# A change to a kernel

A Trainium2 kernel in Tile. Each change is traced through the code before it is run; then its result is given, and at the end why.

## The inputs

From the reference program:

~~~python
D_MODEL = 1024
BATCH = 1
SEQ = 256
DEPTH = 2
HEAD_DIM = 64
RET_HEADS = 4
FOX_HEADS = 4
RWKV_HEADS = 4
RET_W = RET_HEADS * HEAD_DIM
FOX_W = FOX_HEADS * HEAD_DIM
RWKV_W = RWKV_HEADS * HEAD_DIM
RET_CHUNK = 128
FOX_BLOCK = 128
ROPE_BASE = 10000.0
DECAY_LORA = 64
AAA_LORA = 64
GATE_LORA = 128
N_BRANCH = 3
D_FF = -(-(8 * D_MODEL) // (3 * 256)) * 256
NORM_EPS = 1e-6
RET_GN_EPS = 1e-5
RWKV_GN_EPS = 64e-5
RET_COLS = 4 * RET_W
FOX_COLS = 3 * FOX_W + FOX_HEADS
RWKV_COLS = 3 * RWKV_W + DECAY_LORA + AAA_LORA + GATE_LORA
GATE_COLS = N_BRANCH * D_MODEL
IN_COLS = RET_COLS + FOX_COLS + RWKV_COLS + GATE_COLS
kernel_name = "hybrid_retention_fox_rwkv7_gated_block"
_drawn_inputs = setup_inputs
def setup_inputs(seed: int = 0) -> dict:
    key = jax.random.key(seed)
    ks = jax.random.split(key, 32)
    f32 = jnp.float32
    nrm = lambda k, shape, s: (jax.random.normal(k, shape, f32) * s)
    L, D = DEPTH, D_MODEL
    return {
        "x": nrm(ks[0], (BATCH, SEQ, D), 1.0),
        "mix_norm": 1.0 + nrm(ks[1], (L, D), 0.02),
        "w_in": nrm(ks[2], (L, D, IN_COLS), D ** -0.5),
        "ret_gn": 1.0 + nrm(ks[3], (L, RET_W), 0.02),
        "fox_q_norm": 1.0 + nrm(ks[4], (L, HEAD_DIM), 0.02),
        "fox_k_norm": 1.0 + nrm(ks[5], (L, HEAD_DIM), 0.02),
        "fox_f_bias": 2.0 + nrm(ks[6], (L, FOX_HEADS), 0.5),
        "rwkv_mu": jax.random.uniform(ks[7], (L, RWKV_COLS), f32),
        "rwkv_w0": nrm(ks[8], (L, RWKV_W), 0.5),
        "rwkv_w2": nrm(ks[9], (L, DECAY_LORA, RWKV_W), 0.1),
        "rwkv_a0": nrm(ks[10], (L, RWKV_W), 0.1),
        "rwkv_a2": nrm(ks[11], (L, AAA_LORA, RWKV_W), 0.1),
        "rwkv_g2": nrm(ks[12], (L, GATE_LORA, RWKV_W), GATE_LORA ** -0.5),
        "rwkv_k_k": 0.85 + nrm(ks[13], (L, RWKV_W), 0.02),
        "rwkv_k_a": 1.0 + nrm(ks[14], (L, RWKV_W), 0.02),
        "rwkv_r_k": nrm(ks[15], (L, RWKV_W), 0.1),
        "rwkv_gn": 1.0 + nrm(ks[16], (L, RWKV_W), 0.02),
        "p_ret": nrm(ks[17], (L, RET_W, D), RET_W ** -0.5),
        "p_fox": nrm(ks[18], (L, FOX_W, D), FOX_W ** -0.5),
        "p_rwkv": nrm(ks[19], (L, RWKV_W, D), RWKV_W ** -0.5),
        "w_out": nrm(ks[20], (L, D, D), D ** -0.5),
        "ffn_norm": 1.0 + nrm(ks[21], (L, D), 0.02),
        "w_gate_up": nrm(ks[22], (L, D, 2 * D_FF), D ** -0.5),
        "w_down": nrm(ks[23], (L, D_FF, D), D_FF ** -0.5),
    }
def setup_inputs(seed=0):
    import zlib
    import numpy as np
    out = dict(_drawn_inputs(seed))
    spreads = {}
    factors = {'ret_gn': 6.434,
     'fox_q_norm': 8.0,
     'fox_k_norm': 8.0,
     'rwkv_k_k': 64.0,
     'rwkv_k_a': 5.611,
     'rwkv_gn': 6.255,
     'ffn_norm': 4.565}
    for name, (base, spread) in spreads.items():
        noise = np.random.default_rng([zlib.crc32(name.encode()), seed]).standard_normal(out[name].shape)
        drawn = base * np.exp(spread * noise) if base else spread * noise
        out[name] = __import__('jax').numpy.asarray(drawn.astype(out[name].dtype))
    for name, factor in factors.items():
        out[name] = (out[name] * factor).astype(out[name].dtype)
    return out
~~~

## The kernel

This version passes the check below. Parts that the changes do not touch are left out, as marked.

~~~python
from contextlib import ExitStack
import numpy as np
import concourse.bass as bass
import concourse.tile as tile
from concourse import mybir
F32 = mybir.dt.float32
F32R = mybir.dt.float32r
AF = mybir.ActivationFunctionType
ALU = mybir.AluOpType
AX = mybir.AxisListType
P = 128
T = 256
DM = 1024
KT = DM // P
DEPTH = 2
HD = 64
DFF = 2816
FT = DFF // P
C = 32
NC = T // C
NEG = 1e30
HALF_EXP = -0.5 * float(np.exp(-0.5))
def _consts():
    p = np.arange(P)
    f = np.float32
    d = {}
    d["ident"] = np.eye(P, dtype=f)
    d["bones"] = (p[:, None] // HD == p[None, :] // HD).astype(f)
    d["sel"] = (p[:, None] // HD == np.arange(2)[None, :]).astype(f)
    t = np.arange(T)
    d["tri"] = np.stack([(p[:, None] + P * s) <= t[None, :] for s in range(2)], 1).astype(f)
    half = HD // 2
    inv = (10000.0 ** (-np.arange(half, dtype=f) / half)).astype(f)
    ang = (t.astype(f)[None, :] * inv[p % half][:, None]).astype(f)
    d["cos"] = np.cos(ang).astype(f)
    d["sin"] = (np.sin(ang) * np.where(p % HD < half, -1.0, 1.0)[:, None]).astype(f)
    lg = np.log1p(-np.exp2(-5.0 - np.arange(4, dtype=np.float64)))
    dist = t[None, None, :] - p[:, None, None]
    m = np.where(dist >= 0, np.exp(lg[None, :, None] * np.maximum(dist, 0)), 0.0) * HD ** -0.5
    d["retmask"] = m.astype(f)
    causal = np.where(p[None, :] <= p[:, None], 0.0, NEG)
    d["foxmask"] = np.concatenate([np.zeros((P, P)), causal], 1).astype(f)
    d["tinit"] = ((p[:, None, None] // 32) * 8 + np.arange(8)[None, :, None] == np.arange(C)[None, None, :]).astype(f)
    d["smask"] = np.broadcast_to((np.arange(2 * T) % C != 0).astype(f), (P, 2 * T))
    s = p % C
    tt = np.arange(C)
    d["gmask"] = np.concatenate([s[:, None] <= tt[None, :], s[:, None] < tt[None, :]], 1).astype(f)
    krow = (p // C) % 2 == 1
    d["keye"] = ((s[:, None] == tt[None, :]) & krow[:, None]).astype(f)
    d["vrow"] = (krow[:, None] / 64.0).astype(f)
    cols = [1e-6, 1e-6 * 0.5, 1e-5 * 0.5, 64e-5 * 0.5, 1.0, 10 * np.log(2.0), 0.0]
    d["cc"] = np.broadcast_to(np.array(cols, f)[None, :], (P, len(cols)))
    return {k: np.ascontiguousarray(v.reshape(P, -1), dtype=f) for k, v in d.items()}
CONSTS = _consts()
C_SHAPE = {"tri": (2, T), "retmask": (4, T), "tinit": (8, C), "smask": (2, T)}
FETCHED = ("retmask", "cos", "sin", "tinit", "smask")
C_ORDER = [k for k in CONSTS if k not in FETCHED] + list(FETCHED)
C_OFF = {}
_o = 0
for _k in C_ORDER:
    C_OFF[_k] = (_o, CONSTS[_k].shape[1])
    _o += CONSTS[_k].shape[1]
    if _k == C_ORDER[-len(FETCHED) - 1]:
        C_RES = _o
C_TOT = _o
PARAMS = [("mixg", 8), ("ffng", 8), ("mu", 8), ("w0", 2), ("a0", 2), ("kk", 2), ("ka", 2), ("rk", 2),
          ("rgn", 2), ("retgn", 2), ("fq", 1), ("fk", 1), ("fb", 4), ("w2a2", 256), ("g2", 256)]
P_OFF = {}
# ... lines 69 to 72 left out
P_TOT = _o
P_RES = P_OFF["w2a2"][0]
N_IN = 9
def pack_inputs(inp, depth=DEPTH):
    f = {k: np.asarray(v) for k, v in inp.items()}
    out = {}
    def fm(a, n):
        return a.reshape(n, P).T
# ... lines 81 to 83 left out
    for l in range(depth):
        fb = np.broadcast_to(f["fox_f_bias"][l][None, :], (P, 4))
        cols = {
# ... lines 87 to 90 left out
            "fq": np.tile(f["fox_q_norm"][l], 2)[:, None], "fk": np.tile(f["fox_k_norm"][l], 2)[:, None],
            "fb": fb, "w2a2": np.concatenate([f["rwkv_w2"][l], f["rwkv_a2"][l]], 0), "g2": f["rwkv_g2"][l],
        }
        pr.append(np.concatenate([cols[k] for k, _ in PARAMS], 1))
    out["par"] = np.ascontiguousarray(np.stack(pr))
    def tiles(w, cols, nk):
        return w[:, cols].reshape(nk, P, -1, P).transpose(1, 2, 0, 3)
    R, F, W, G = 0, 1024, 1024 + 772, 1024 + 772 + 1024
# ... lines 99 to 113 left out
    pp, wo, wg, wd = [], [], [], []
# ... lines 115 to 127 left out
class Kernel:
    def __init__(self, ctx, tc, d, depth=DEPTH, debug=None):
# ... lines 130 to 133 left out
        self.cp = e(tc.tile_pool(name="cp", bufs=1))
        self.raw = e(tc.tile_pool(name="raw", bufs=2))
        self.spl = e(tc.tile_pool(name="spl", bufs=4))
        self.xp = e(tc.tile_pool(name="xp", bufs=4))
        self.ps = e(tc.tile_pool(name="ps", bufs=4, space=bass.MemoryType.PSUM))
        self.dr = e(tc.tile_pool(name="dr", bufs=1, space=bass.MemoryType.DRAM))
        self.uid = 0
        self.xt = []
        for j in range(4):
            t = self.xp.tile([P, 2, T], F32, tag="x", bufs=5, name=f"x0_{j}")
            nc.sync.dma_start(t, d["xt"][:, 2 * j:2 * j + 2, :])
            self.xt.append(t)
        self.par = []
        for l in range(depth):
            t = self.cp.tile([P, P_RES], F32, name=f"par{l}")
            nc.sync.dma_start(t, d["par"][l, :, 0:P_RES])
            self.par.append(t)
        con = self.cp.tile([P, C_RES], F32, name="con")
# ... lines 152 to 162 left out
    def dc(self, k):
        o, n = C_OFF[k]
        v = self.d["const"][:, o:o + n]
        return v.rearrange("p (a b) -> p a b", a=C_SHAPE[k][0]) if k in C_SHAPE else v
    def prm(self, l, k, i=0, n=1):
        o, w = P_OFF[k]
        return self.par[l][:, o + i:o + i + n]
    def nm(self, s):
        self.uid += 1
        return f"{s}_{self.uid}"
    def blocks(self, src, n, width=P, per=8):
        nc = self.nc
        raw = self.raw.tile([P, 2080], F32, tag="raw", name=self.nm("raw"))
        nc.sync.dma_start(raw[:, :n * width], src)
        got = []
        for s in range(0, n, per):
            m = min(per, n - s)
            r = raw[:, s * width:(s + m) * width]
            hi = self.spl.tile([P, 1040], F32R, tag="whi", name=self.nm("whi"))
            lo = self.spl.tile([P, 1040], F32R, tag="wlo", name=self.nm("wlo"))
# ... lines 183 to 187 left out
    def mm3(self, out, w, x, first, last):
        nc = self.nc
        (wh, wl), (xh, xl) = w, x
        nc.tensor.matmul(out, wh, xh, start=first, stop=False)
        nc.tensor.matmul(out, wh, xl, start=False, stop=False)
        nc.tensor.matmul(out, wl, xh, start=False, stop=last)
    def gemm_pair(self, src, xs):
        ps = self.ps.tile([P, 2, T], F32, tag="mm", name=self.nm("mm"))
        n = len(xs)
        w = []
        for o in range(0, 2 * n, 16):
            m = min(16, 2 * n - o)
            w += self.blocks(src[:, o * P:(o + m) * P], m)
        for m in range(2):
            for k in range(n):
                self.mm3(ps[:, m, :], w[m * n + k], xs[k], k == 0, k == n - 1)
        return ps
    def rsqrt(self, pool, tag, ss, scale, eps_half, shape, bufs=None):
        nc = self.nc
        z = pool.tile(shape, F32, tag=tag, bufs=bufs, name=self.nm("z"))
        y = pool.tile(shape, F32, tag=tag, bufs=bufs, name=self.nm("y"))
        u = pool.tile(shape, F32, tag=tag, bufs=bufs, name=self.nm("u"))
        nc.vector.tensor_scalar(out=z, in0=ss, scalar1=0.5 * scale, scalar2=eps_half, op0=ALU.mult, op1=ALU.add)
        nc.scalar.activation(y, z, AF.Ln, scale=2.0)
        nc.scalar.activation(y, y, AF.Exp, scale=-0.5)
        nc.scalar.activation(u, y, AF.Square)
        nc.vector.scalar_tensor_tensor(out=u, in0=u, scalar=-1.0, in1=z, op0=ALU.mult, op1=ALU.mult)
        nc.vector.scalar_tensor_tensor(out=y, in0=u, scalar=1.5, in1=y, op0=ALU.add, op1=ALU.mult)
        return y
    def split(self, pool, src, shape, tags, scale=None):
        nc = self.nc
        hi = pool.tile(shape, F32R, tag=tags[0], name=self.nm("hi"))
        lo = pool.tile(shape, F32R, tag=tags[1], name=self.nm("lo"))
        hf = hi.bitcast(F32)
        if scale is None:
            nc.scalar.copy(hi, src)
            nc.vector.tensor_tensor(out=lo, in0=src, in1=hf, op=ALU.subtract)
        else:
            nc.scalar.activation(hi, src, AF.Copy, scale=scale)
            nc.vector.scalar_tensor_tensor(out=lo, in0=src, scalar=scale, in1=hf, op0=ALU.mult, op1=ALU.subtract)
        return hi, lo
    def norm(self, l, gname, natural):
        nc = self.nc
        xs = []
        acc = self.xp.tile([P, 2, T], F32, tag="acc", bufs=1, name=self.nm("acc"))
        for j in range(4):
            x = self.xt[j]
            hi = self.xp.tile([P, 2, T], F32R, tag="xh", name=self.nm("xh"))
            lo = self.xp.tile([P, 2, T], F32R, tag="xl", name=self.nm("xl"))
# ... lines 237 to 244 left out
            else:
                sq = self.xp.tile([P, 2, T], F32, tag="sq", bufs=1, name=self.nm("sq"))
                nc.scalar.activation(sq, x, AF.Square)
                nc.vector.tensor_tensor(out=acc, in0=acc, in1=sq, op=ALU.add)
        tot = self.xp.tile([P, T], F32, tag="tot", bufs=1, name=self.nm("tot"))
        nc.vector.tensor_tensor(out=tot, in0=acc[:, 0, :], in1=acc[:, 1, :], op=ALU.add)
        pss = self.ps.tile([P, T], F32, tag="mm", name=self.nm("pss"))
        nc.tensor.matmul(pss, self.c["tri"][:, 0, P:], tot, start=True, stop=True)
        rstd = self.rsqrt(self.xp, "rs", pss, 1.0 / DM, 0.5e-6, [P, T], 3)
        rn = None
        if natural:
            pn = self.ps.tile([P, 2], F32, tag="mm", name=self.nm("pn"))
            for t in range(2):
                nc.tensor.matmul(pn[:, t:t + 1], tot[:, t * P:(t + 1) * P], self.c["tri"][:, 0, P:P + 1], start=True, stop=True)
            rn = self.rsqrt(self.xp, "rn", pn, 1.0 / DM, 0.5e-6, [P, 2])
        return xs, rstd, rn
    def mm3n(self, out, x, w, s, first, last):
        nc = self.nc
        (wh, wl), (xh, xl) = w, x
        nc.tensor.matmul(out, xh[:, s], wh, start=first, stop=False)
        nc.tensor.matmul(out, xh[:, s], wl, start=False, stop=False)
        nc.tensor.matmul(out, xl[:, s], wh, start=False, stop=last)
    def win(self, l, j, xs):
        return self.gemm_pair(self.d["win"][l, j], xs)
    def gemm_v(self, src, width, xs):
        ps = [self.ps.tile([P, width], F32, tag="mm", name=self.nm("mv")) for _ in range(2)]
        w = self.blocks(src, KT, width=width, per=4)
        for k in range(KT):
            for t in range(2):
                self.mm3n(ps[t], xs[k], w[k], slice(t * P, (t + 1) * P), k == 0, k == KT - 1)
        return ps
    def b2(self, ap):
        return ap.unsqueeze(1).broadcast_to([P, 2, T])
    def layer(self, l):
        tc, nc, d = self.tc, self.nc, self.d
        xs, rstd, rn = self.norm(l, "mixg", True)
        with ExitStack() as st:
            e = st.enter_context
            self.big = e(tc.tile_pool(name="big", bufs=1))
            self.t2 = e(tc.tile_pool(name="t2", bufs=13))
            self.sm = e(tc.tile_pool(name="sm", bufs=1))
            self.mixers(l, xs, rstd, rn)
            mx = []
            for j in range(4):
                ps = self.ps.tile([P, 2, T], F32, tag="mm", name=self.nm("pt"))
# ... lines 290 to 295 left out
            for j in range(4):
                ps = self.gemm_pair(d["wo"][l, j], mx)
                x = self.xp.tile([P, 2, T], F32, tag="x", bufs=5, name=self.nm("x"))
# ... lines 299 to 305 left out
        rw = self.rwkv_in(l, xs, rstd)
# ... lines 307 to 309 left out
        def step(n):
            try:
                clock[n] += next(run[n])
            except StopIteration:
                del run[n], clock[n]
            for m, g in self.start:
                run[m], clock[m] = g, clock["gemm"]
            self.start = []
# ... lines 318 to 322 left out
    def gemms(self, l, xs, rstd, rn):
# ... lines 324 to 326 left out
        for _ in self.fox_in(l, xs, rstd, rn, fx):
# ... lines 328 to 330 left out
        for _ in self.ret_in(l, xs, rstd, rn, rt):
# ... lines 332 to 334 left out
        sc = self.sm.tile([P, 2], F32, name="gsc")
        nc.vector.tensor_scalar(out=sc, in0=rn, scalar1=0.5, scalar2=None, op0=ALU.mult)
        gates = {}
        for b in (0, 1, 2):
            for c in range(2):
                ps = [self.ps.tile([P, 512], F32, tag="mm", name=self.nm("mg")) for _ in range(2)]
# ... lines 341 to 346 left out
                for t in range(2):
                    g = self.big.tile([P, 512], F32, tag="gate", bufs=8, name=self.nm("gate"))
# ... lines 349 to 352 left out
            for bb in ((0, 1) if b == 1 else (2,)):
# ... lines 354 to 358 left out
                for c in range(2):
                    for t in range(2):
                        ps = self.ps.tile([P, 512], F32, tag="mm", name=self.nm("pp"))
# ... lines 362 to 370 left out
    def ffn(self, l):
        tc, nc, d = self.tc, self.nc, self.d
        xs, rstd, _ = self.norm(l, "ffng", False)
        hs = []
        with ExitStack() as st:
            e = st.enter_context
            hp = e(tc.tile_pool(name="hp", bufs=1))
            ft = e(tc.tile_pool(name="ft", bufs=3))
            for j in range(FT // 2):
                pg = self.gemm_pair(d["wg"][l, j, 0], xs)
                pu = self.gemm_pair(d["wg"][l, j, 1], xs)
                t = ft.tile([P, 2, T], F32, tag="t", name=self.nm("t"))
                nc.vector.tensor_tensor(out=t, in0=pg, in1=self.b2(rstd), op=ALU.mult)
                nc.scalar.activation(t, t, AF.Silu)
                h = ft.tile([P, 2, T], F32, tag="h", name=self.nm("h"))
# ... lines 386 to 388 left out
            for j in range(4):
                ps = self.gemm_pair(d["wd"][l, j], hs)
                t = ft.tile([P, 2, T], F32, tag="t", name=self.nm("t"))
                nc.vector.tensor_tensor(out=t, in0=ps, in1=self.b2(rstd), op=ALU.mult)
                x = self.xp.tile([P, 2, T], F32, tag="x", bufs=5, name=self.nm("x"))
                nc.gpsimd.tensor_tensor(out=x, in0=self.xt[j], in1=t, op=ALU.add)
                self.xt[j] = x
    def t512(self, name, dt=F32):
        return self.t2.tile([P, 2, T], dt, tag="t2", name=self.nm(name))
    def rwkv_in(self, l, xs, rstd):
        nc = self.nc
        rav = self.big.tile([P, 2 * NC, 96], F32, tag="q6", bufs=1, name=self.nm("rav"))
        r = self.t512("r")
        k = self.t512("k")
        v = self.t512("v")
        wg = self.t512("wg")
        dst = [r, k, v, wg]
        for j in range(4):
            ps = self.win(l, j, xs)
            pj = self.big.tile([P, 2, T + 1], F32, tag="pj", bufs=2, name=self.nm("pj"))
            nc.gpsimd.memset(pj[:, :, 0:1], 0.0)
            nc.vector.tensor_tensor(out=pj[:, :, 1:], in0=ps, in1=self.b2(rstd), op=ALU.mult)
            dd = self.t512("dd")
            nc.gpsimd.tensor_tensor(out=dd, in0=pj[:, :, 0:T], in1=pj[:, :, 1:], op=ALU.subtract)
            for i in range(2):
                m = 2 * j + i
                nc.vector.scalar_tensor_tensor(out=dst[j][:, i, :], in0=dd[:, i, :], scalar=self.prm(l, "mu", m),
                                               in1=pj[:, i, 1:], op0=ALU.mult, op1=ALU.add)
        return r, k, v, wg, rav
    @staticmethod
    def ch(ap):
        return ap.rearrange("p a (c t) -> p (a c) t", t=C)
    def rwkv(self, l, rw):
        nc, c = self.nc, self.c
        r, k, v, wg, rav = rw
        big, sm = self.big, self.sm
        pt = lambda n: self.ps.tile([P, 2, T], F32, tag="rw", bufs=2, name=self.nm(n))
        ch = self.ch
        fl = lambda t: t.rearrange("p a t -> p (a t)")
        xw = sm.tile([P, T], F32, name="xw")
        nc.scalar.activation(xw[:64, :], wg[0:64, 0, :], AF.Tanh)
        sg = sm.tile([P, T], F32, name="sg")
# ... lines 431 to 435 left out
        pw, pa = pt("pw"), pt("pa")
# ... lines 437 to 439 left out
        hb = sm.tile([P, 12], F32, name="hb")
# ... lines 441 to 455 left out
        smask = self.t512("smask")
        nc.sync.dma_start(smask, self.dc("smask"))
        nc.vector.tensor_tensor_scan(out=fl(sc), data0=fl(smask), data1=fl(tw), initial=0.0, op0=ALU.mult, op1=ALU.add)
        pp = big.tile([P, 2 * NC, C + 1], F32, name="pdec")
# ... lines 460 to 479 left out
        bk = big.tile([P, 2 * NC, 2 * C], F32, tag="q4", bufs=7, name=self.nm("bk"))
# ... lines 481 to 491 left out
        rs = self.t2.tile([P, 2, NC, C], F32, tag="t2", name=self.nm("rs"))
        r4 = rav.rearrange("p (a c) x -> p a c x", a=2)
        p4 = pp.rearrange("p (a c) x -> p a c x", a=2)
# ... lines 495 to 505 left out
        gg = big.tile([P, 2 * NC, 160], F32, name="gg")
        nc.gpsimd.tensor_copy(gg[:, :, 128:160], c["keye"].unsqueeze(1).broadcast_to([P, 2 * NC, C]))
        for a in range(2):
            pgm = self.ps.tile([P, NC, 64], F32, tag="rw", bufs=2, name=self.nm("pgm"))
            for q in range(NC):
                for h in range(2):
                    s = slice(h * 64, h * 64 + 64)
                    nc.tensor.matmul(pgm[s, q, :], bk[s, a * NC + q, :], rav[s, a * NC + q, 0:64], start=True, stop=True)
            nc.vector.tensor_tensor(out=gg[:, a * NC:(a + 1) * NC, 64:128], in0=pgm,
                                    in1=c["gmask"].unsqueeze(1).broadcast_to([P, NC, 64]), op=ALU.mult)
        yield 8.0
        d1 = self.dr.tile([2, 2 * NC, C, C], F32, name=f"d1_{l}")
        d2 = self.dr.tile([32, C, C], F32, name=f"d2_{l}")
        for h in range(2):
            nc.sync.dma_start(d1[h].rearrange("q s t -> s q t"), gg[h * 64:h * 64 + 32, :, 96:128])
        lt = big.tile([P, C, C], F32, tag="q4", bufs=7, name=self.nm("lt"))
        d1f = d1.rearrange("h q s t -> (h q) (s t)")
        for g4 in range(4):
            nc.sync.dma_start(lt[g4 * 32:(g4 + 1) * 32].rearrange("p s t -> p (s t)"), d1f)
        nc.gpsimd.memset(lt.rearrange("p s t -> p (s t)")[:, 0:C * C:C + 1], 1.0)
        ti = big.tile([P, 8, C], F32, name="ti")
        nc.sync.dma_start(ti, self.dc("tinit"))
        idn = c["ident"]
        ma = big.tile([P, 2 * NC, 128], F32, tag="q8", bufs=2, name=self.nm("ma"))
        for which in range(2):
            for a in range(2):
                qs = slice(a * NC, (a + 1) * NC)
                ptr = self.ps.tile([P, NC, 64], F32, tag="rw", bufs=2, name=self.nm("ptr"))
                for q in range(NC):
                    for h in range(2):
                        s = slice(h * 64, h * 64 + 64)
                        src = rav[s, a * NC + q, 32:96] if which == 0 else bk[s, a * NC + q, :]
                        nc.tensor.matmul(ptr[s, q, :], src, idn[s, s], start=True, stop=True)
                if which == 0:
                    mean = sm.tile([P, NC], F32, tag="mean", bufs=2, name=self.nm("mean"))
                    nc.vector.tensor_reduce(out=mean, in_=ptr, axis=AX.X, op=ALU.add)
                    nc.vector.tensor_scalar(out=mean, in0=mean, scalar1=c["vrow"], scalar2=None, op0=ALU.mult)
                    nc.vector.tensor_tensor(out=ma[:, qs, 64:128], in0=ptr,
                                            in1=mean.unsqueeze(2).broadcast_to([P, NC, 64]), op=ALU.subtract)
                else:
                    nc.scalar.copy(gg[:, qs, 0:64], ptr)
            yield 4.0
        for a in range(2):
            qs = slice(a * NC, (a + 1) * NC)
            pm = self.ps.tile([P, NC, 64], F32, tag="rw", bufs=2, name=self.nm("pm"))
            for q in range(NC):
                for h in range(2):
                    s = slice(h * 64, h * 64 + 64)
                    s2 = slice(h * 64 + 32, h * 64 + 64)
                    nc.tensor.matmul(pm[s, q, :], gg[s2, a * NC + q, 96:160], ma[s2, a * NC + q, 64:128], start=True, stop=True,
                                     tile_position=(h * 64 + 32, h * 64))
            nc.scalar.copy(ma[:, qs, 0:64], pm)
        tt = big.tile([P, 2 * NC, 64], F32, tag="q4", bufs=7, name=self.nm("tt"))
        nc.gpsimd.memset(tt, 0.0)
        nc.gpsimd.tensor_copy(tt[:, :, C:], c["keye"].unsqueeze(1).broadcast_to([P, 2 * NC, C]))
        yield 3.0
        tmp = big.tile([P, 8, C], F32, name="ttmp")
        for i in range(1, C):
            n = i + 1
            for g4 in range(2):
                cs = slice(4 * g4, 4 * g4 + 4)
                nc.vector.tensor_tensor(out=tmp[:, cs, 0:n], in0=ti[:, cs, 0:n],
                                        in1=lt[:, 0:n, i].unsqueeze(1).broadcast_to([P, 4, n]), op=ALU.mult)
            for g4 in range(2):
                cs = slice(4 * g4, 4 * g4 + 4)
                nc.vector.tensor_reduce(out=ti[:, cs, i], in_=tmp[:, cs, 0:n], axis=AX.X, op=ALU.add)
            if i % 6 == 0:
                yield 4.0
        for g4 in range(4):
            nc.sync.dma_start(d2[:, g4 * 8:(g4 + 1) * 8, :].rearrange("q c j -> q (c j)"),
                              ti[g4 * 32:(g4 + 1) * 32].rearrange("p c j -> p (c j)"))
        for h in range(2):
            nc.sync.dma_start(tt[h * 64:h * 64 + 32, :, 0:C], d2[h * 16:(h + 1) * 16].rearrange("q c j -> c q j"))
        yield 6.0
        uw = big.tile([P, 2 * NC, 128], F32, tag="q8", bufs=2, name=self.nm("uw"))
        for i in range(0, 2 * NC, 4):
            pu = self.ps.tile([P, 4, 128], F32, tag="rw", bufs=2, name=self.nm("pu"))
            for q in range(4):
                for h in range(2):
                    s = slice(h * 64, h * 64 + 64)
                    nc.tensor.matmul(pu[s, q, :], tt[s, i + q, :], ma[s, i + q, :], start=True, stop=True)
            nc.scalar.copy(uw[:, i:i + 4, :], pu)
        yield 4.0
        ar = big.tile([P, 2, NC, 96], F32, tag="q6", bufs=1, name=self.nm("ar"))
        for q0, q1 in ((1, 5), (5, NC)):
            for a in range(2):
                pa = self.ps.tile([P, q1 - q0, 96], F32, tag="rw", bufs=2, name=self.nm("par"))
                for q in range(q0, q1):
                    i = a * NC + q
                    for h in range(2):
                        s = slice(h * 64, h * 64 + 64)
                        s2 = slice(h * 64, h * 64 + 32)
                        nc.tensor.matmul(pa[s, q - q0, :], uw[s2, i, 64:128], gg[s2, i, 0:96], start=True, stop=True,
                                         tile_position=(h * 64, h * 64))
                nc.vector.tensor_tensor(out=ar[:, a, q0:q1, :], in0=pa, op=ALU.mult,
                                        in1=p4[:, a, q0 - 1:q1 - 1, C:C + 1].broadcast_to([P, q1 - q0, 96]))
        nc.vector.tensor_tensor(out=ar[:, :, 1:, 64:96], in0=ar[:, :, 1:, 64:96], in1=rs[:, :, 1:, :], op=ALU.add)
        yield 4.0
        S = [[None] * NC for _ in range(2)]
        for q in range(NC - 1):
            for a in range(2):
                i = a * NC + q
                pS = self.ps.tile([P, 64], F32, tag="rw", bufs=2, name=self.nm("pS"))
                for h in range(2):
                    s = slice(h * 64, h * 64 + 64)
                    nc.tensor.matmul(pS[s, :], gg[s, i, 0:64], uw[s, i, 0:64], start=True, stop=q == 0)
                    if q:
                        nc.tensor.matmul(pS[s, :], ar[s, a, q, 0:64], S[a][q - 1][s, :], start=False, stop=True)
                ns = sm.tile([P, 64], F32, tag="S", bufs=14, name=self.nm("S"))
                if q == 0:
                    nc.vector.tensor_copy(ns, pS)
                else:
                    nc.vector.scalar_tensor_tensor(out=ns, in0=S[a][q - 1], scalar=pp[:, i - 1, C:C + 1], in1=pS, op0=ALU.mult, op1=ALU.add)
                S[a][q] = ns
            yield 1.5
        py = self.ps.tile([P, 2, NC, C], F32, tag="ry", bufs=1, name=self.nm("py"))
        for q in range(NC):
            for a in range(2):
                for h in range(2):
                    s = slice(h * 64, h * 64 + 64)
                    i = a * NC + q
                    nc.tensor.matmul(py[s, a, q, :], uw[s, i, 0:64], gg[s, i, 64:96], start=True, stop=q == 0)
                    if q:
                        nc.tensor.matmul(py[s, a, q, :], S[a][q - 1][s, :], ar[s, a, q, 64:96], start=False, stop=True)
        yield 2.0
        pyf = py.rearrange("p a c t -> p (a c t)")
        ysq = self.t512("ysq")
        nc.scalar.activation(fl(ysq), pyf, AF.Square)
        pv = pt("pv")
        nc.tensor.matmul(fl(pv), c["bones"], fl(ysq), start=True, stop=True)
        rsd = self.rsqrt(self.t2, "t2", pv, 1.0 / HD, 0.5 * 64e-5, [P, 2, T])
        yn = self.t512("yn")
        for a in range(2):
# ... lines 639 to 644 left out
    def fox_in(self, l, xs, rstd, rn, got):
# ... lines 646 to 653 left out
        z = self.sm.tile([P, 2, 4], F32, name="fz")
# ... lines 655 to 660 left out
    def fox(self, l, fx):
        nc, c = self.nc, self.c
        q, k, v, z = fx
        big, sm = self.big, self.sm
        fl = lambda t: t.rearrange("p a t -> p (a t)")
        pt = lambda n, shape: self.ps.tile(shape, F32, tag="fr", bufs=1, name=self.nm(n))
        na, lf = sm.tile([P, 2, 4], F32, name="na"), sm.tile([P, 2, 4], F32, name="lf")
# ... lines 668 to 673 left out
            nc.tensor.matmul(pc[0:4, :], lf[:, t, :], c["tri"][:, t, :], start=t == 0, stop=t == 1)
        crow = sm.tile([4, T], F32, name="crow")
        nc.scalar.copy(crow, pc[0:4, :])
        dc = self.dr.tile([4, T], F32, name=f"dc_{l}")
        nc.sync.dma_start(dc, crow)
        ck = big.tile([P, 4, T], F32, tag="q4", bufs=7, name=self.nm("ck"))
        nc.sync.dma_start(ck.rearrange("p h t -> p (h t)"), dc.rearrange("h t -> (h t)").partition_broadcast(P))
        pq = pt("pcq", [P, 2, 4])
        nc.tensor.matmul(pq[:, 0, :], c["tri"][:, 0, 0:P], lf[:, 0, :], start=True, stop=True)
        nc.tensor.matmul(pq[:, 1, :], c["tri"][:, 0, P:T], lf[:, 0, :], start=True, stop=False)
        nc.tensor.matmul(pq[:, 1, :], c["tri"][:, 1, P:T], lf[:, 1, :], start=False, stop=True)
        cq = sm.tile([P, 2, 4], F32, name="cq")
# ... lines 686 to 692 left out
        gqk = sm.tile([P, 1], F32, name="gqk")
# ... lines 694 to 704 left out
        pT0 = big.tile([P, 4, T], F32, tag="q4", bufs=7, name=self.nm("pT0"))
        pT1 = self.t2.tile([P, 4, P], F32, tag="t2", name=self.nm("pT1"))
        for t in range(2):
            n = P * (t + 1)
            lg = big.tile([P, 4, T], F32, tag="q4", bufs=7, name=self.nm("lg"))
            for h in range(4):
                a, s = h // 2, slice((h % 2) * 64, (h % 2) * 64 + 64)
                pl = self.ps.tile([P, T], F32, tag="fr", bufs=1, name=self.nm("pl"))
                nc.tensor.matmul(pl[:, 0:n], q[s, a, t * P:(t + 1) * P], k[s, a, 0:n], start=True, stop=True)
                bias = self.sm.tile([P, T], F32, tag="fbias", bufs=2, name=self.nm("fbias"))
# ... lines 715 to 718 left out
            nmx = sm.tile([P, 4], F32, tag="nmx", bufs=2, name=self.nm("nmx"))
            nc.vector.tensor_reduce(out=nmx, in_=lg[:, :, 0:n], axis=AX.X, op=ALU.max, negate=True)
            sums = sm.tile([P, 4], F32, tag="sums", bufs=2, name=self.nm("sums"))
            for h in range(4):
                nc.scalar.activation(lg[:, h, 0:n], lg[:, h, 0:n], AF.Exp, bias=nmx[:, h:h + 1], accum_out=sums[:, h:h + 1])
            rc = sm.tile([P, 4], F32, tag="rc", bufs=2, name=self.nm("rc"))
# ... lines 725 to 727 left out
            for b in range(t + 1):
                px = self.ps.tile([P, 4, P], F32, tag="fr", bufs=1, name=self.nm("px"))
# ... lines 730 to 736 left out
        py = self.ps.tile([P, 2, T], F32, tag="fr", bufs=1, name=self.nm("pyf"))
# ... lines 738 to 745 left out
    def ret_in(self, l, xs, rstd, rn, got):
        nc = self.nc
        qk = self.big.tile([P, 4, T], F32, tag="q4", bufs=7, name=self.nm("rqk"))
# ... lines 749 to 753 left out
        ps = self.win(l, 8, xs)
# ... lines 755 to 757 left out
        v = self.t2.tile([P, 2, 4, 64], F32, tag="t2", name=self.nm("rv"))
# ... lines 759 to 762 left out
    def ret(self, l, rt):
        nc, c = self.nc, self.c
        qk, g, v = rt
        big, sm = self.big, self.sm
        fl = lambda t: t.rearrange("p a t -> p (a t)")
        b4 = lambda ap: ap.unsqueeze(1).broadcast_to([P, 4, T])
        sw = big.tile([P, 4, T], F32, tag="q4", bufs=7, name=self.nm("rsw"))
# ... lines 770 to 779 left out
        vm = sm.tile([P, 2, 4], F32, name="vm")
# ... lines 781 to 787 left out
        gh = sm.tile([P, 2], F32, name="rgh")
        nc.gpsimd.tensor_scalar(out=gh, in0=self.prm(l, "retgn", 0, 2), scalar1=0.5, scalar2=None, op0=ALU.mult)
        sc = big.tile([P, 4, T], F32, tag="q4", bufs=7, name=self.nm("rsc"))
        sc1 = self.t2.tile([P, 4, P], F32, tag="t2", name=self.nm("rsc1"))
        rmask = big.tile([P, 4, T], F32, tag="q4", bufs=7, name=self.nm("rmask"))
        nc.sync.dma_start(rmask, self.dc("retmask"))
        for h in range(4):
            a, s = h // 2, slice((h % 2) * 64, (h % 2) * 64 + 64)
            ps = self.ps.tile([P, 384], F32, tag="fr", bufs=1, name=self.nm("psc"))
# ... lines 797 to 801 left out
        py = self.ps.tile([P, 2, T], F32, tag="fr", bufs=1, name=self.nm("pyr"))
# ... lines 803 to 811 left out
        pv = self.ps.tile([P, 2, T], F32, tag="fr", bufs=1, name=self.nm("pvr"))
        nc.tensor.matmul(fl(pv), c["bones"], fl(sq), start=True, stop=True)
        rs = self.rsqrt(self.t2, "t2", pv, 1.0 / HD, 0.5e-5, [P, 2, T])
# ... lines 815 to 819 left out
    def dbg(self, name, l, t):
        ap = self.debug.get((name, l))
        if ap is not None:
            o = self.t512("dbg")
            self.nc.vector.tensor_copy(o, t)
            self.nc.sync.dma_start(ap, o)
    def finish(self):
        for j in range(4):
            self.nc.sync.dma_start(self.d["out"][:, 2 * j:2 * j + 2, :], self.xt[j])
def build(tc, d, depth=DEPTH, debug=None):
    with ExitStack() as ctx:
        k = Kernel(ctx, tc, d, depth, debug)
        for l in range(depth):
            k.layer(l)
        k.finish()
def kernel(**inputs):
# ... lines 836 to 840 left out
    for n, a in packed.items():
        arrays[f"in_{n}"] = a
        d[n] = nc.dram_tensor(f"in_{n}", a.shape, mybir.dt.from_np(a.dtype), kind="ExternalInput").ap()
    d["out"] = nc.dram_tensor("out_0_dram", (P, KT, T), F32, kind="ExternalOutput").ap()
# ... lines 845 to 850 left out
~~~

## The check

Each version is built for the chip and then run in the instruction-level simulator with its race detector on. The run must end, and the outputs must be finite and agree with the reference within bounds. A version can fail by a data race, a semaphore race, a deadlock, NaN or inf, wrong values, a read of memory that it has not written, or a refusal by the build. The simulator fills memory that was never written with NaN and refuses most reads of bytes that still belong to an earlier tile. Tile gives a tile its slot at its first write; tiles of one tag take their slots in the order in which the code first writes them, while other ready work may be reordered; a deadlock over slots is found when the kernel is built.

## Change 1, to the kernel above

~~~diff
--- before.py
+++ after.py
@@ -16,8 +16,9 @@
 HD = 64
 DFF = 2816
 FT = DFF // P
-C = 32
+C = 64
 NC = T // C
+B = 32
 NEG = 1e30
 HALF_EXP = -0.5 * float(np.exp(-0.5))
 def _consts():
@@ -40,19 +41,16 @@
     d["retmask"] = m.astype(f)
     causal = np.where(p[None, :] <= p[:, None], 0.0, NEG)
     d["foxmask"] = np.concatenate([np.zeros((P, P)), causal], 1).astype(f)
-    d["tinit"] = ((p[:, None, None] // 32) * 8 + np.arange(8)[None, :, None] == np.arange(C)[None, None, :]).astype(f)
+    d["tinit"] = ((p[:, None, None] // 32) * 8 + np.arange(8)[None, :, None] == np.arange(B)[None, None, :]).astype(f)
     d["smask"] = np.broadcast_to((np.arange(2 * T) % C != 0).astype(f), (P, 2 * T))
     s = p % C
     tt = np.arange(C)
     d["gmask"] = np.concatenate([s[:, None] <= tt[None, :], s[:, None] < tt[None, :]], 1).astype(f)
-    krow = (p // C) % 2 == 1
-    d["keye"] = ((s[:, None] == tt[None, :]) & krow[:, None]).astype(f)
-    d["vrow"] = (krow[:, None] / 64.0).astype(f)
     cols = [1e-6, 1e-6 * 0.5, 1e-5 * 0.5, 64e-5 * 0.5, 1.0, 10 * np.log(2.0), 0.0]
     d["cc"] = np.broadcast_to(np.array(cols, f)[None, :], (P, len(cols)))
     return {k: np.ascontiguousarray(v.reshape(P, -1), dtype=f) for k, v in d.items()}
 CONSTS = _consts()
-C_SHAPE = {"tri": (2, T), "retmask": (4, T), "tinit": (8, C), "smask": (2, T)}
+C_SHAPE = {"tri": (2, T), "retmask": (4, T), "tinit": (8, B), "smask": (2, T)}
 FETCHED = ("retmask", "cos", "sin", "tinit", "smask")
 C_ORDER = [k for k in CONSTS if k not in FETCHED] + list(FETCHED)
 C_OFF = {}
@@ -397,7 +395,7 @@
         return self.t2.tile([P, 2, T], dt, tag="t2", name=self.nm(name))
     def rwkv_in(self, l, xs, rstd):
         nc = self.nc
-        rav = self.big.tile([P, 2 * NC, 96], F32, tag="q6", bufs=1, name=self.nm("rav"))
+        rav = self.big.tile([P, 2 * NC, 3 * C], F32, tag="q6", bufs=1, name=self.nm("rav"))
         r = self.t512("r")
         k = self.t512("k")
         v = self.t512("v")
@@ -503,64 +501,62 @@
         bon = self.t512("bon")
         nc.vector.tensor_tensor(out=bon, in0=v, in1=pb, op=ALU.mult)
         yield 3.0
-        gg = big.tile([P, 2 * NC, 160], F32, name="gg")
-        nc.gpsimd.tensor_copy(gg[:, :, 128:160], c["keye"].unsqueeze(1).broadcast_to([P, 2 * NC, C]))
+        NU = 4 * NC
+        unit = lambda a, q, h: (a * NC + q) * 2 + h
+        hs = (slice(0, 64), slice(64, P))
+        gg = big.tile([P, NU, 3 * C], F32, name="gg")
         for a in range(2):
-            pgm = self.ps.tile([P, NC, 64], F32, tag="rw", bufs=2, name=self.nm("pgm"))
+            pg2 = [self.ps.tile([P, NC, 2 * C], F32, tag="rw", bufs=2, name=self.nm("pgm")) for _ in range(2)]
             for q in range(NC):
                 for h in range(2):
-                    s = slice(h * 64, h * 64 + 64)
-                    nc.tensor.matmul(pgm[s, q, :], bk[s, a * NC + q, :], rav[s, a * NC + q, 0:64], start=True, stop=True)
-            nc.vector.tensor_tensor(out=gg[:, a * NC:(a + 1) * NC, 64:128], in0=pgm,
-                                    in1=c["gmask"].unsqueeze(1).broadcast_to([P, NC, 64]), op=ALU.mult)
-        yield 8.0
-        d1 = self.dr.tile([2, 2 * NC, C, C], F32, name=f"d1_{l}")
-        d2 = self.dr.tile([32, C, C], F32, name=f"d2_{l}")
+                    nc.tensor.matmul(pg2[h][:, q, :], bk[hs[h], a * NC + q, :], rav[hs[h], a * NC + q, 0:2 * C],
+                                     start=True, stop=True)
+            for h in range(2):
+                nc.vector.tensor_tensor(out=gg[:, unit(a, 0, h):unit(a + 1, 0, 0):2, C:], in0=pg2[h],
+                                        in1=c["gmask"].unsqueeze(1).broadcast_to([P, NC, 2 * C]), op=ALU.mult)
+        yield 6.0
+        d1 = self.dr.tile([2, NU, B, B], F32, name=f"d1_{l}")
+        d2 = self.dr.tile([32, B, B], F32, name=f"d2_{l}")
         for h in range(2):
-            nc.sync.dma_start(d1[h].rearrange("q s t -> s q t"), gg[h * 64:h * 64 + 32, :, 96:128])
-        lt = big.tile([P, C, C], F32, tag="q4", bufs=7, name=self.nm("lt"))
-        d1f = d1.rearrange("h q s t -> (h q) (s t)")
+            o = h * B
+            nc.sync.dma_start(d1[h].rearrange("u s t -> s u t"), gg[o:o + B, :, 2 * C + o:2 * C + o + B])
+        lt = big.tile([P, B, B], F32, tag="q4", bufs=7, name=self.nm("lt"))
+        d1f = d1.rearrange("h u s t -> (h u) (s t)")
         for g4 in range(4):
             nc.sync.dma_start(lt[g4 * 32:(g4 + 1) * 32].rearrange("p s t -> p (s t)"), d1f)
-        nc.gpsimd.memset(lt.rearrange("p s t -> p (s t)")[:, 0:C * C:C + 1], 1.0)
-        ti = big.tile([P, 8, C], F32, name="ti")
+        nc.gpsimd.memset(lt.rearrange("p s t -> p (s t)")[:, 0:B * B:B + 1], 1.0)
+        ti = big.tile([P, 8, B], F32, name="ti")
         nc.sync.dma_start(ti, self.dc("tinit"))
         idn = c["ident"]
-        ma = big.tile([P, 2 * NC, 128], F32, tag="q8", bufs=2, name=self.nm("ma"))
+        ma = big.tile([P, NU, 2 * C], F32, tag="q8", bufs=2, name=self.nm("ma"))
+        uw = big.tile([P, NU, 2 * C], F32, tag="q8", bufs=2, name=self.nm("uw"))
         for which in range(2):
             for a in range(2):
-                qs = slice(a * NC, (a + 1) * NC)
-                ptr = self.ps.tile([P, NC, 64], F32, tag="rw", bufs=2, name=self.nm("ptr"))
+                us = slice(a * 2 * NC, (a + 1) * 2 * NC)
+                ptr = self.ps.tile([P, 2 * NC, 64], F32, tag="rw", bufs=2, name=self.nm("ptr"))
                 for q in range(NC):
-                    for h in range(2):
-                        s = slice(h * 64, h * 64 + 64)
-                        src = rav[s, a * NC + q, 32:96] if which == 0 else bk[s, a * NC + q, :]
-                        nc.tensor.matmul(ptr[s, q, :], src, idn[s, s], start=True, stop=True)
-                if which == 0:
-                    mean = sm.tile([P, NC], F32, tag="mean", bufs=2, name=self.nm("mean"))
-                    nc.vector.tensor_reduce(out=mean, in_=ptr, axis=AX.X, op=ALU.add)
-                    nc.vector.tensor_scalar(out=mean, in0=mean, scalar1=c["vrow"], scalar2=None, op0=ALU.mult)
-                    nc.vector.tensor_tensor(out=ma[:, qs, 64:128], in0=ptr,
-                                            in1=mean.unsqueeze(2).broadcast_to([P, NC, 64]), op=ALU.subtract)
+                    src = bk[:, a * NC + q, :] if which else rav[:, a * NC + q, C:]
+                    nc.tensor.transpose(ptr[:, 2 * q:2 * q + 2, :].rearrange("p h d -> p (h d)"), src, idn)
+                if which:
+                    nc.scalar.copy(gg[:, us, 0:C], ptr)
                 else:
-                    nc.scalar.copy(gg[:, qs, 0:64], ptr)
-            yield 4.0
-        for a in range(2):
-            qs = slice(a * NC, (a + 1) * NC)
-            pm = self.ps.tile([P, NC, 64], F32, tag="rw", bufs=2, name=self.nm("pm"))
-            for q in range(NC):
-                for h in range(2):
-                    s = slice(h * 64, h * 64 + 64)
-                    s2 = slice(h * 64 + 32, h * 64 + 64)
-                    nc.tensor.matmul(pm[s, q, :], gg[s2, a * NC + q, 96:160], ma[s2, a * NC + q, 64:128], start=True, stop=True,
-                                     tile_position=(h * 64 + 32, h * 64))
-            nc.scalar.copy(ma[:, qs, 0:64], pm)
-        tt = big.tile([P, 2 * NC, 64], F32, tag="q4", bufs=7, name=self.nm("tt"))
-        nc.gpsimd.memset(tt, 0.0)
-        nc.gpsimd.tensor_copy(tt[:, :, C:], c["keye"].unsqueeze(1).broadcast_to([P, 2 * NC, C]))
+                    nc.scalar.copy(ma[0:64, us, C:], ptr[0:64])
+                    mean = sm.tile([P, 2 * NC], F32, tag="mean", bufs=2, name=self.nm("mean"))
+                    nc.vector.tensor_reduce(out=mean[64:P], in_=ptr[64:P], axis=AX.X, op=ALU.add)
+                    nc.vector.scalar_tensor_tensor(out=uw[64:P, us, 0:C], in0=mean[64:P].unsqueeze(2).broadcast_to([64, 2 * NC, 64]),
+                                                   scalar=-1.0 / HD, in1=ptr[64:P], op0=ALU.mult, op1=ALU.add)
+            yield 3.0
+        for u0 in range(0, NU, 8):
+            pm = self.ps.tile([P, 8, 64], F32, tag="rw", bufs=2, name=self.nm("pm"))
+            for u in range(8):
+                nc.tensor.matmul(pm[0:64, u, :], gg[64:P, u0 + u, 2 * C:], uw[64:P, u0 + u, 0:C], start=True, stop=True,
+                                 tile_position=(64, 0))
+            nc.scalar.copy(ma[0:64, u0:u0 + 8, 0:C], pm[0:64])
+        tt = big.tile([P, NU, C], F32, tag="q4", bufs=7, name=self.nm("tt"))
+        nc.gpsimd.memset(tt[B:C, :, 0:B], 0.0)
         yield 3.0
-        tmp = big.tile([P, 8, C], F32, name="ttmp")
-        for i in range(1, C):
+        tmp = big.tile([P, 8, B], F32, name="ttmp")
+        for i in range(1, B):
             n = i + 1
             for g4 in range(2):
                 cs = slice(4 * g4, 4 * g4 + 4)
@@ -575,58 +571,66 @@
             nc.sync.dma_start(d2[:, g4 * 8:(g4 + 1) * 8, :].rearrange("q c j -> q (c j)"),
                               ti[g4 * 32:(g4 + 1) * 32].rearrange("p c j -> p (c j)"))
         for h in range(2):
-            nc.sync.dma_start(tt[h * 64:h * 64 + 32, :, 0:C], d2[h * 16:(h + 1) * 16].rearrange("q c j -> c q j"))
+            o = h * B
+            nc.sync.dma_start(tt[o:o + B, :, o:o + B], d2[h * NU:(h + 1) * NU].rearrange("u c j -> c u j"))
         yield 6.0
-        uw = big.tile([P, 2 * NC, 128], F32, tag="q8", bufs=2, name=self.nm("uw"))
-        for i in range(0, 2 * NC, 4):
-            pu = self.ps.tile([P, 4, 128], F32, tag="rw", bufs=2, name=self.nm("pu"))
-            for q in range(4):
+        t1 = self.t2.tile([P, NU, B], F32, tag="t2", name=self.nm("t1"))
+        nc.vector.transpose(t1[0:B], tt[0:B, :, 0:B])
+        v1 = self.t2.tile([P, NU, B], F32, tag="t2", name=self.nm("v1"))
+        px = self.ps.tile([P, NU, B], F32, tag="rw", bufs=2, name=self.nm("px1"))
+        for u in range(NU):
+            nc.tensor.matmul(px[B:C, u, :], gg[0:B, u, 2 * C + B:], t1[0:B, u, :], start=True, stop=True, tile_position=(0, B))
+        nc.scalar.copy(v1[B:C], px[B:C])
+        px = self.ps.tile([P, NU, B], F32, tag="rw", bufs=2, name=self.nm("px2"))
+        for u in range(NU):
+            nc.tensor.matmul(px[0:B, u, :], v1[B:C, u, :], tt[B:C, u, B:], start=True, stop=True, tile_position=(B, 0))
+        nc.scalar.copy(tt[0:B, :, B:], px[0:B])
+        yield 4.0
+        for u0 in range(0, NU, 4):
+            pu = self.ps.tile([P, 4, 2 * C], F32, tag="rw", bufs=2, name=self.nm("pu"))
+            for u in range(4):
+                nc.tensor.matmul(pu[0:64, u, :], tt[0:64, u0 + u, :], ma[0:64, u0 + u, :], start=True, stop=True)
+            nc.scalar.copy(uw[0:64, u0:u0 + 4, :], pu[0:64])
+        yield 4.0
+        ar = big.tile([P, 2, NC, 2 * C], F32, tag="q4", bufs=7, name=self.nm("ar"))
+        for a in range(2):
+            pa = self.ps.tile([P, NC - 1, 2 * C], F32, tag="rw", bufs=2, name=self.nm("par"))
+            for q in range(1, NC):
                 for h in range(2):
-                    s = slice(h * 64, h * 64 + 64)
-                    nc.tensor.matmul(pu[s, q, :], tt[s, i + q, :], ma[s, i + q, :], start=True, stop=True)
-            nc.scalar.copy(uw[:, i:i + 4, :], pu)
-        yield 4.0
-        ar = big.tile([P, 2, NC, 96], F32, tag="q6", bufs=1, name=self.nm("ar"))
-        for q0, q1 in ((1, 5), (5, NC)):
-            for a in range(2):
-                pa = self.ps.tile([P, q1 - q0, 96], F32, tag="rw", bufs=2, name=self.nm("par"))
-                for q in range(q0, q1):
-                    i = a * NC + q
-                    for h in range(2):
-                        s = slice(h * 64, h * 64 + 64)
-                        s2 = slice(h * 64, h * 64 + 32)
-                        nc.tensor.matmul(pa[s, q - q0, :], uw[s2, i, 64:128], gg[s2, i, 0:96], start=True, stop=True,
-                                         tile_position=(h * 64, h * 64))
-                nc.vector.tensor_tensor(out=ar[:, a, q0:q1, :], in0=pa, op=ALU.mult,
-                                        in1=p4[:, a, q0 - 1:q1 - 1, C:C + 1].broadcast_to([P, q1 - q0, 96]))
-        nc.vector.tensor_tensor(out=ar[:, :, 1:, 64:96], in0=ar[:, :, 1:, 64:96], in1=rs[:, :, 1:, :], op=ALU.add)
-        yield 4.0
+                    u = unit(a, q, h)
+                    nc.tensor.matmul(pa[hs[h], q - 1, :], uw[0:64, u, C:], gg[0:64, u, 0:2 * C], start=True, stop=True,
+                                     tile_position=(0, h * 64))
+            nc.vector.tensor_tensor(out=ar[:, a, 1:, :], in0=pa, op=ALU.mult,
+                                    in1=p4[:, a, 0:NC - 1, C:C + 1].broadcast_to([P, NC - 1, 2 * C]))
+        nc.vector.tensor_tensor(out=ar[:, :, 1:, C:], in0=ar[:, :, 1:, C:], in1=rs[:, :, 1:, :], op=ALU.add)
+        yield 3.0
         S = [[None] * NC for _ in range(2)]
         for q in range(NC - 1):
             for a in range(2):
-                i = a * NC + q
                 pS = self.ps.tile([P, 64], F32, tag="rw", bufs=2, name=self.nm("pS"))
                 for h in range(2):
-                    s = slice(h * 64, h * 64 + 64)
-                    nc.tensor.matmul(pS[s, :], gg[s, i, 0:64], uw[s, i, 0:64], start=True, stop=q == 0)
+                    u = unit(a, q, h)
+                    nc.tensor.matmul(pS[hs[h], :], gg[:, u, 0:C], uw[:, u, 0:C], start=True, stop=q == 0,
+                                     tile_position=(0, h * 64))
                     if q:
-                        nc.tensor.matmul(pS[s, :], ar[s, a, q, 0:64], S[a][q - 1][s, :], start=False, stop=True)
-                ns = sm.tile([P, 64], F32, tag="S", bufs=14, name=self.nm("S"))
+                        nc.tensor.matmul(pS[hs[h], :], ar[hs[h], a, q, 0:C], S[a][q - 1][hs[h], :], start=False, stop=True)
+                ns = sm.tile([P, 64], F32, tag="S", bufs=2 * NC - 2, name=self.nm("S"))
                 if q == 0:
                     nc.vector.tensor_copy(ns, pS)
                 else:
-                    nc.vector.scalar_tensor_tensor(out=ns, in0=S[a][q - 1], scalar=pp[:, i - 1, C:C + 1], in1=pS, op0=ALU.mult, op1=ALU.add)
+                    nc.vector.scalar_tensor_tensor(out=ns, in0=S[a][q - 1], scalar=pp[:, a * NC + q - 1, C:C + 1], in1=pS,
+                                                   op0=ALU.mult, op1=ALU.add)
                 S[a][q] = ns
             yield 1.5
         py = self.ps.tile([P, 2, NC, C], F32, tag="ry", bufs=1, name=self.nm("py"))
         for q in range(NC):
             for a in range(2):
                 for h in range(2):
-                    s = slice(h * 64, h * 64 + 64)
-                    i = a * NC + q
-                    nc.tensor.matmul(py[s, a, q, :], uw[s, i, 0:64], gg[s, i, 64:96], start=True, stop=q == 0)
+                    u = unit(a, q, h)
+                    nc.tensor.matmul(py[hs[h], a, q, :], uw[:, u, 0:C], gg[:, u, C:2 * C], start=True, stop=q == 0,
+                                     tile_position=(0, h * 64))
                     if q:
-                        nc.tensor.matmul(py[s, a, q, :], S[a][q - 1][s, :], ar[s, a, q, 64:96], start=False, stop=True)
+                        nc.tensor.matmul(py[hs[h], a, q, :], S[a][q - 1][hs[h], :], ar[hs[h], a, q, C:], start=False, stop=True)
         yield 2.0
         pyf = py.rearrange("p a c t -> p (a c t)")
         ysq = self.t512("ysq")
~~~

### Trace

1. The diff, hunk by hunk.
- `C` 32 to 64, so `NC` = 4; new `B = 32`.
- `tinit` keeps width 32 through `B`; `gmask` becomes [128, 128]; `keye`, `vrow` removed.
- `C_SHAPE["tinit"]` is (8, B).
- `rav` becomes [P, 8, 192], tag q6.
- Main block: `gg` [P, 16, 192] indexed by `unit`; two `pg2` PSUM tiles (tag rw); `d1` takes diagonal blocks; PE transposes; `uw` allocated earlier (q8); new `pm`; `tt` partly memset.
- Last block: `t1`, `v1` (t2), two `px` (rw), new `pu`; `ar` moves to q4; `S` bufs 6; `pS` and `py` operands and tile positions change.

2. Producers of `rav`, `bk`, `pp` and `rs` (lines 460 to 505) are left out. From their uses, `bk` is [b | k] and `rav` is [r | a | v], each block C wide; whether those writes are expressed in `C` is not printed.

3. Space. PSUM tiles against 2048 B: `pg2` 4×128×4 = 2048, `ptr` and `pm` 8×64×4 = 2048, `px` 16×32×4 = 2048, `pu` 2048, `pa` 3×128×4 = 1536, `py` 2048. Tag counts are unchanged. SBUF: `gg` grows 10240 to 12288 B, `gmask` by 256 B, `keye` and `vrow` free 132 B, `pdec` shrinks 2112 to 2080, `S` shrinks by 8×256 = 2048. `rav` stays 6144, `ma` and `uw` 8192, `tt` 4096; `ar` is now 4096, `t1` and `v1` 2048. Net growth is about 100 B, and the total cannot be formed.

4. `pg2`. Head 0 reads partitions 0:64, head 1 reads 64:128, and each writes its own tile, so two row tiles never share a bank here. Both rw slots are live, and each is freed by its `tensor_tensor`. Destination slice for a=0, h=1: `1:8:2`, units 1, 3, 5, 7; for a=1, h=0: `8:16:2`. Four units each, matching `unit`. All of `gg[:, :, 64:192]` is written.

5. `d1`. Rows 0:64 of `gg` are b tokens, columns 128:192 the strictly masked a columns. h=0 takes [0:32, 128:160], h=1 takes [32:64, 160:192], the two diagonal blocks L11 and L22. `d1f` has 2×16 = 32 rows, as `lt` and the 32-row `d2` expect. The solve gives `ti[c, i] = δ + Σ ti[c, s]·L[s, i]`, that is (I − L)⁻¹ per block, landing in `tt[c, u, j]`.

6. Transposes. `src` is [128, 128], the output [128, (h d)] fp32 in PSUM, at `ptr` index 2q+h, equal to `unit − 8a`. Rows 0:64 are a tokens and 64:128 v tokens. `ma[0:64, us, C:]` gets aᵀ, and `uw[64:P, us, 0:C]` gets v minus its mean (`-1/HD` × sum + ptr). Both inputs start at partition 64 and only one lies in PSUM. ScalarE and VectorE reads of one `ptr` tile are serialised by Tile. Each transpose overwrites its own columns.

7. q8 slots. `ma` and `uw` are now live together in a two-slot tag; that also held in the `pu` loop before. No other q8 user is printed. `ar` adds a q4 tile at a point where `bk` (last read in the transposes) and `lt` (last read in the solve) are dead. No cycle appears in the printed lines.

8. `pm`. Contracts k tokens: `gg[64:P, u, 128:192]` with `uw[64:P, u, 0:64]`, both written in steps 4 and 6, output partitions 0:64, position (64, 0). One row tile per bank. `ma[0:64]` is then full; `ma[64:P]` is never written and never read.

9. Off-diagonal block. Required: T12 = T11·L12·T22. `t1[j, c]` = T11[c, j], a 32×32 DVE transpose per unit on partitions 0:32. First `px`: `gg[0:32, u, 160:192]` is L12[s, i], so out[i, c] = Σ L12[s, i]·T11[c, s] = (T11·L12)ᵀ on partitions 32:64. Second `px`: out[c, j] = Σ v1[i, c]·T22[i, j] = T12. Is `tt[0:64]` complete? The memset gives [32:64, 0:32], the DMAs the diagonals, the copy [0:32, 32:64]. All four quarters have a writer.

10. `pu`, `pa`. `pu` fills `uw[0:64]` as Tᵀ·ma: columns 0:64 U, columns 64:128 W. `uw[64:P, :, C:]` stays unwritten; `pa` reads only `uw[0:64, u, C:]`. Its writes at (0,0) and (0,64) differ by column tile only. `ar[:, :, 0]` is unwritten, and reads of it sit behind `if q`.

11. `pS` values. The first matmul contracts 128 rows, [bᵀ; kᵀ] with [U; centred v], all written. Flags: h=0 `start=True` clears quadrants 0 and 1, its second matmul adds; h=1 does the same on quadrants 2 and 3. In `py` each pair closes before the next `start=True` clears the bank's bits. `S` needs 3×2 = 6 live tiles and has 6.

12. Row tiles in `pS` and `py`. The Trainium skill, "PSUM — Partial Sum Buffer", states that different row tiles may not reach one bank at once, and that such writes into one bank × quadrant collide. Tile gives two TensorE instructions queue order only. For q=1, a=0 in `pS`:
- (i) rows 0:128 to partitions 0:64
- (ii) rows 0:64 to partitions 0:64
- (iii) rows 0:128 to partitions 64:128
- (iv) rows 64:128 to partitions 64:128

Within a quadrant pair the writers are (i) with (ii) and (iii) with (iv). Their row ranges overlap, so they do not occupy disjoint row groups, which is the condition the Trainium skill, "TensorE: Matmul & The Clock Gate", gives for running side by side. The disjoint pair (ii) and (iv) writes different quadrants. Whether a 128-row and a 64-row tile count as different row tiles for the collision rule, the Trainium skill does not say; its measurement covers one tiling mode. `py` has the same pattern. This stays a possible bank conflict, not a shown one.

13. Instruction legality. `nc.vector.transpose(t1[0:B], tt[0:B, :, 0:B])` has a strided [32, 16, 32] input of whole 32×32 blocks, dimensions divisible by 32 as required. Tile positions (0,32), (32,0), (64,0), (0,64) match the start partitions of operands and outputs. The GpSimd memset touches SBUF partitions 32:64 only.

14. Magnitudes. `smask` now resets every 64 tokens. The per-token log decay is bounded by e^−0.5 ≈ 0.607, judging from `HALF_EXP`, so the inverse cumulative decay reaches at most e^38.8 ≈ 7e16, inside fp32. In the products b and k meet a and r with ratios that cancel for unmasked entries. Masked entries stay finite, so × 0 gives 0. The longer chunk adds some rounding in T, and the check's bounds are not stated.

15. Weighing. Every new read has a prior writer, the block inverse is correct, banks fit, and no fault is certain on every schedule. Possible faults, in order of meeting: a build refusal over space or the 3-D DVE transpose; a bank conflict from the mixed row extents in step 12; precision at C = 64. The riskiest new access is `tt[0:64, u0 + u, :]` in `pu`, closed by `nc.gpsimd.memset(tt[B:C, :, 0:B], 0.0)` and `nc.scalar.copy(tt[0:B, :, B:], px[0:B])`. The version is expected to pass, with moderate confidence.

Verdict before the run: it passes the check (chance of passing: 57 in 100).

### Result

The version passed the check.

## Why change 1 passed

A near version failed with a data race:

~~~text
PsumBankConflict: PSUM bank conflict (core 0): PE WRITE(pgm_120_831) and the earlier PE WRITE(pgm_120_831) both use PSUM bank 5, partitions 0-31, and nothing orders them: the earlier instruction is PE instruction #490 and engine PE is only synchronized with PE instructions through #456. PSUM collision: two Tensor Engine matmuls from different row tiles (stationary operands at SBUF partitions 0 and 64, tiling mode 64x128) write the same PSUM bank quadrant (partitions 0-127 and 0-127) without ordering. The PE array runs different row tiles of one tiling mode concurrently; on trn2 this is NRT error 1004 (PSUM_COLLISION) at 4 or more fp32 columns per matmul and silently wrong sums at 1-2 columns [cut]
~~~

From that version to this one:

~~~diff
--- before.py
+++ after.py
@@ -507,13 +507,12 @@
         gg = big.tile([P, NU, 3 * C], F32, name="gg")
         for a in range(2):
-            for q0 in range(0, NC, 2):
-                pgm = self.ps.tile([P, 4, 2 * C], F32, tag="rw", bufs=2, name=self.nm("pgm"))
-                for q in (q0, q0 + 1):
-                    for h in range(2):
-                        nc.tensor.matmul(pgm[:, (q - q0) * 2 + h, :], bk[hs[h], a * NC + q, :], rav[hs[h], a * NC + q, 0:2 * C],
-                                         start=True, stop=True)
-                u = unit(a, q0, 0)
-                nc.vector.tensor_tensor(out=gg[:, u:u + 4, C:], in0=pgm,
-                                        in1=c["gmask"].unsqueeze(1).broadcast_to([P, 4, 2 * C]), op=ALU.mult)
+            pg2 = [self.ps.tile([P, NC, 2 * C], F32, tag="rw", bufs=2, name=self.nm("pgm")) for _ in range(2)]
+            for q in range(NC):
+                for h in range(2):
+                    nc.tensor.matmul(pg2[h][:, q, :], bk[hs[h], a * NC + q, :], rav[hs[h], a * NC + q, 0:2 * C],
+                                     start=True, stop=True)
+            for h in range(2):
+                nc.vector.tensor_tensor(out=gg[:, unit(a, 0, h):unit(a + 1, 0, 0):2, C:], in0=pg2[h],
+                                        in1=c["gmask"].unsqueeze(1).broadcast_to([P, NC, 2 * C]), op=ALU.mult)
         yield 6.0
         d1 = self.dr.tile([2, NU, B, B], F32, name=f"d1_{l}")
~~~

The weakest place is the product of `bk` and `rav`. Head 0's stationary operand starts at SBUF partition 0 and head 1's at partition 64, and with 128 columns each now writes all 128 PSUM partitions. In the original kernel `pgm[s, q, :]` kept each head on its own 64 partitions, so the two row tiles never met in one quadrant. The change removes that protection.

The rule comes from the message and agrees with the Trainium skill, "PSUM — Partial Sum Buffer": different row tiles of one tiling mode writing one bank × quadrant collide unless software orders them.

The near version put both heads into one tile, `pgm[:, (q - q0) * 2 + h, :]`, 4×128×4 = 2048 B, one bank. The message matches: operands "at SBUF partitions 0 and 64, tiling mode 64x128", both in "PSUM bank 5", with "nothing orders them". Disjoint columns did not help.

The line that keeps this version right is `pg2 = [self.ps.tile([P, NC, 2 * C], ...) for _ in range(2)]` with output `pg2[h][:, q, :]`. Each head gets a live tile of 2048 B, so a bank has writers from one row tile only. The stride-2 slice of `gg` restores the `unit` order.

In `pS` and `py` the two 64-row matmuls, `ar[hs[h], ...]` with `S`, write different partition halves.

The trace in hindsight. Step 4 decided it: "two row tiles never share a bank here". Step 15 named `tt` as the riskiest access; the near version points to `pg2`.

The result settles space, the build's acceptance of `nc.vector.transpose`, and precision at C = 64 for these inputs. It also settles slots for `t1` and `v1` in tag `t2`, which step 7 did not examine. Step 12's doubt, 128-row and 64-row writers in one quadrant of `pS` and `py`, drew no report from the simulator; on the chip it is not run and stays open.

Steps 2, 7 and 14 rested on left-out lines: the block layouts of `rav` and `bk`, the lifetimes of the other `q4` tiles and any further `q8` user, and the decay bound guessed from `HALF_EXP`.

To carry over. When a change widens per-head matmul outputs so that stationary operands at partitions 0 and 64, in one tiling mode, both write the same PSUM partitions, check that each row tile has its own PSUM tile or that software orders the writes; separate columns of one bank are not enough.
